# A change to a kernel

A Trainium2 kernel in raw Bass. Each change is traced through the code before it is run; then its result is given, and at the end why.

## The inputs

From the reference program:

~~~python
D_MODEL = 1024
BATCH = 1
SEQ = 512
DEPTH = 2
N_MIXERS = 2
SSM_GROUP = 16
SSM_GROUPS = D_MODEL // SSM_GROUP
SSM_STATE = 64
DT_MIN = 1e-3
DT_MAX = 1e-1
SSM_C_STD = 0.5
SB_HEADS = 16
SB_HEAD_DIM = D_MODEL // SB_HEADS
Q_BLOCK = 128
FFN_HIDDEN = -(-8 * D_MODEL // (3 * 256)) * 256
DEEPNORM_ALPHA = (2 * DEPTH) ** 0.25
DEEPNORM_BETA = (8 * DEPTH) ** -0.25
LN_EPS = 1e-5
N_SSM_LAYERS = (DEPTH + 1) // 2
N_SB_LAYERS = DEPTH // 2
A_GROUPS = 8
A_GROUP_DIM = 64
A_WIDTH = A_GROUPS * A_GROUP_DIM
A_CHUNK = 128
B_HEADS = 8
B_HEAD_DIM = 64
B_WIDTH = B_HEADS * B_HEAD_DIM
B_BRANCHES = ((128, 1), (512, 4), (2048, 16))
B_BLOCK = 128
C_HEADS = 4
C_DK = 128
C_DV = 256
C_GATE_RANK = 16
C_TAU = 16.0
C_CHUNK = 64
D_FF = 2816
CONV_W = 3
EPS = 1e-6
NEG = -1e30
N_EVEN = (DEPTH + 1) // 2
N_ODD = DEPTH // 2
EVEN_IN = 2 * A_WIDTH + 3 * B_WIDTH
ODD_IN = 2 * C_HEADS * C_DK + 2 * C_HEADS * C_DV + C_GATE_RANK
_drawn_inputs = setup_inputs
def setup_inputs(seed=0):
    out = dict(first_inputs(seed))
    for name, value in second_inputs(seed + 1).items():
        if name != "x":
            out[name + "_2"] = value
    return out
def setup_inputs(seed=0):
    import zlib
    import numpy as np
    out = dict(_drawn_inputs(seed))
    spreads = {}
    factors = {'ssm_a_re': 8.0,
     'ev_a_ln_g_2': 3.069,
     'ev_a_ln_b_2': 8.0,
     'ev_q_g_2': 8.0,
     'ev_k_g_2': 8.0,
     'ffn_conv_b_2': 6.837}
    for name, (base, spread) in spreads.items():
        noise = np.random.default_rng([zlib.crc32(name.encode()), seed]).standard_normal(out[name].shape)
        drawn = base * np.exp(spread * noise) if base else spread * noise
        out[name] = __import__('jax').numpy.asarray(drawn.astype(out[name].dtype))
    for name, factor in factors.items():
        out[name] = (out[name] * factor).astype(out[name].dtype)
    return out
~~~

## The kernel

This version passes the check below. Parts that the changes do not touch are left out, as marked.

~~~python
import math
from contextlib import ExitStack
import concourse.bass as bass
from concourse import mybir
ALU = mybir.AluOpType
ACT = mybir.ActivationFunctionType
AX = mybir.AxisListType
F32 = mybir.dt.float32
F32R = mybir.dt.float32r
I32 = mybir.dt.int32
P = 128
SEQ = 512
D = 1024
DC = D // P
# ... lines 15 to 17 left out
DEPTH = 2
ALPHA = (2 * DEPTH) ** 0.25
LN_EPS = 1e-5
RMS_EPS = 1e-6
GROUPS, GH, GP = 64, 16, 64
PAIRS = GROUPS // 2
TAU = 8
NCH = SEQ // TAU
LAGS = TAU + 1
# ... lines 27 to 39 left out
KB = 1024
# ... lines 41 to 69 left out
def build_blocks(nc, t, out):
    ST = plan_stages()
    run = list(ST)
    with ExitStack() as ctx:
# ... lines 74 to 78 left out
        def at(name, shape, offset, dtype=F32):
            return nc.alloc_sbuf_tensor_at(name, shape, dtype, offset=offset)
        def new(name, shape, dtype=F32):
# ... lines 82 to 84 left out
            here = top[0]
# ... lines 86 to 91 left out
        bank = [psum[:, i, :] for i in range(8)]
# ... lines 93 to 95 left out
        xhi, xhi_at = new("x_hi", [P, DC, SEQ], F32R)
        xlo, _ = new("x_lo", [P, DC, SEQ], F32R)
        res, res_at = new("residual", [P, DC, SEQ])
        hhi, hid_at = new("hidden_hi", [P, FC, SEQ], F32R)
        hlo, _ = new("hidden_lo", [P, FC, SEQ], F32R)
        tmp_a, tmp_at = new("tmp_a", [P, 2, SEQ])
# ... lines 102 to 111 left out
        marks, _ = new("marks", [P, 16])
# ... lines 113 to 126 left out
        d_bc, _ = new("d_rows", [P, 512])
        prm_st = at("param_rows", [NROW, P], wst_at + 12 * KB)
        conv_st = at("conv_rows", [CROW, 2, P], wst_at + 12 * KB + 512)
        small_st = at("small_rows", [SROW, P], wst_at + 12 * KB + 1536)
# ... lines 131 to 142 stand in the diff
        states = at("states", [P, NCH + 1, 2, PAIRS], whi_at)
        seg_pow = at("segment_powers", [P, 2, SEGS, 2, PAIRS], hid_at + 68 * KB)
        s_tmp = at("state_tmp", [P, SEGS * (SEGS - 1) // 2 * 2 * PAIRS], tmp_at)
        a_st = at("a_stage", [PAIRS, 3, 2 * GP], whi_at + 24 * KB)
        dt_st = at("dt_stage", [PAIRS, 2], whi_at + 26 * KB - 512)
        sp_ = at("ssm_scalars", [P, 24, PAIRS], whi_at + 26 * KB)
        lam = at("lam_powers", [P, 2, LAGS, PAIRS], whi_at + 29 * KB)
        ki = at("exp_bits", [P, PAIRS], whi_at + 29 * KB + 2304 + 256, I32)
        ll = at("lam_step", [P, 2, 2, PAIRS], whi_at + 17 * KB + 512)
        lam_neg = at("lam_powers_neg", [P, 2, LAGS, PAIRS], whi_at + 20 * KB)
        lam_rev = at("lam_powers_down", [P, 2, TAU, PAIRS], whi_at + 18 * KB)
        bt = at("b_cols", [P, 2, GH, PAIRS], wst_at)
        ct = at("c_cols", [P, 2, PAIRS, GH], wst_at + 4 * KB)
        bb = at("b_bar", [P, 2, 2 * GH, PAIRS], wst_at + 8 * KB)
        l_tmp = at("lam_tmp", [P, 2, GH, PAIRS], tmp_at)
        y_gelu = at("y_gelu", [P, 4, SEQ], tmp_at)
        x_perm = at("x_by_group", [P, 32, TAU, GH], hid_at)
# ... lines 160 to 165 left out
        drop = at("drop", [P, 2, STICK], tmp_at)
        keep = at("keep", [P, 2, STICK], hid_at + 76 * KB)
        lnp = at("ln_part", [P, STICK], tmp_at + 10 * KB)
        drop_sum = at("drop_sums", [P, 3 * P], hid_at + 86 * KB)
        after, _ = new("mask_after", [P, P])
# ... lines 171 to 226 left out
        part_done, evac_done = sem("part_done"), sem("evac_done")
# ... lines 228 to 236 left out
        w_ready, pool_link, k_done, k_copied, toe_zero, toe_ready, toe_last = (
            sem(n) for n in "w_ready pool_link k_done k_copied toe_zero toe_ready toe_last".split())
        s_in, s_copied, tr_x, xhi_done, xd_ready, scan_done = (
            sem(n) for n in "s_in s_copied tr_x xhi_done xd_ready scan_done".split())
        y_done, y_copied, tr_y, gelu_done = (sem(n) for n in "y_done y_copied tr_y gelu_done".split())
        x_ready, x_permuted = sem("x_ready"), sem("x_permuted")
# ... lines 243 to 270 left out
        def linker(eng, s):
            count = [0]
            def link(ins):
                count[0] += 1
                ins.then_inc(s, 1)
                eng.wait_ge(s, count[0])
# ... lines 277 to 286 left out
        def tile_source(name, i, half, first=0):
# ... lines 288 to 307 left out
        def tile_view(w, name, half):
            if "down" in name:
                return w[:, half, 0:DOWN_K * P].rearrange("p (k n) -> p k n", k=DOWN_K)
            return w[:, half, :].rearrange("p (k n) -> p k n", k=DC)
# ... lines 312 to 319 stand in the diff
            sp.dma_start(a_st[:, 1, :], t["ssm_a_im"][0].rearrange("(j g) p -> j (g p)", g=2)).then_inc(ld_a, 16)
            sp.dma_start(dt_st[:, :], t["ssm_log_dt"][0].rearrange("(j g) -> j g", g=2)).then_inc(ld_a, 16)
            for ri, name in enumerate(("ssm_b_re", "ssm_b_im")):
                sp.dma_start(b_st[:, ri, :], t[name][0].rearrange("(j g) p h -> j (g p h)", g=2)).then_inc(ld_b, 16)
            xv = t["x"][0].rearrange("(c s) (hf f) -> hf c s f", s=TAU, hf=2)
            for hf in range(2):
                sp.dma_start(xnat[hf * 64:hf * 64 + 64, :, :], xv[hf]).then_inc(ld_x, 16)
            for ri, name in enumerate(("ssm_c_re", "ssm_c_im")):
# ... lines 328 to 330 left out
            for hf in range(2):
                sp.dma_start(d_bc[hf * 64:hf * 64 + 64, :],
                             t["ssm_d"][:, hf * 512:hf * 512 + 512].to_broadcast([64, 512])).then_inc(ld_d, 16)
# ... lines 334 to 347 left out
            sp.wait_ge(w_ready, 8)
            sp.wait_ge(prm_copied, 1)
            sp.wait_ge(k_done, 4)
            sp.wait_ge(k_copied, 4)
            sp.wait_ge(toe_zero, 1)
# ... lines 353 to 370 left out
        def _(pool):
# ... lines 372 to 377 left out
                                    pattern=[[1, P]], channel_multiplier=-1).then_inc(consts, 1)
            link(nc.gpsimd.memset(up_to[:, :], 1.0))
            nc.gpsimd.affine_select(out=up_to[:, :], in_=up_to[:, :], compare_op=ALU.is_ge, fill=0.0, base=0,
                                    pattern=[[-1, P]], channel_multiplier=1).then_inc(consts, 1)
# ... lines 382 to 388 stand in the diff
            shape = [P, 4, LAGS, GH]
            def still():
                nc.gpsimd.tensor_tensor(pool_pad[:, :], one_col[:, :], one_col[:, :], ALU.mult)
            with pool.Fori(0, PAIRS // 4) as i:
                js = bass.ds(i * 4, 4)
                l4, neg4 = ([x[:, ri, :, js].rearrange("p k j -> p j k").unsqueeze(3).to_broadcast(shape) for ri in range(2)]
                            for x in (lam, lam_neg))
                c4 = [ct[:, ri, js, :].unsqueeze(2).to_broadcast(shape) for ri in range(2)]
# ... lines 397 to 408 left out
                nc.gpsimd.tensor_tensor(wi, wi, w_tmp[:, :, :, :], ALU.add).then_inc(w_ready, 1)
                pool.wait_ge(w_ready, i + 1)
            pool.wait_ge(toe_zero, 1)
            pool.wait_ge(k_copied, 4)
            for s in range(TOE_POOL, TAU):
# ... lines 414 to 424 left out
            def deviation_sums(n):
                pool.wait_ge(evac_done, chunk_done(n, 1))
                sum_link(nc.gpsimd.tensor_tensor(acc, res[:, 0, :], res[:, 1, :], ALU.add))
                pool.wait_ge(shift_done, n + 1)
                for c in range(1, DC - 1):
                    if c < 4:
                        pool.wait_ge(ln_shifted, n * DC + c + 1)
                    else:
                        pool.wait_ge(evac_done, chunk_done(n, c))
# ... lines 434 to 441 left out
            def square_sums(n):
                for c in range(DC - 1):
                    pool.wait_ge(evac_done, chunk_done(n, c))
# ... lines 445 to 452 left out
            pool.wait_ge(evac_done, ST["k"].evac1)
# ... lines 454 to 461 left out
            pool.wait_ge(evac_done, ST["v"].evac1)
# ... lines 463 to 479 left out
            pool.wait_ge(x_ready, 5 * DC)
# ... lines 481 to 496 left out
            pool.wait_ge(evac_done, ST["ev_vb"].evac1)
# ... lines 498 to 502 left out
            for c in range(4):
                nc.gpsimd.tensor_copy(xhi[:, c, :], u_f[:, c, :]).then_inc(gm_hi, 1)
                pool.wait_ge(gm_hi, c + 1)
                nc.gpsimd.tensor_tensor(xlo[:, c, :], u_f[:, c, :], xhi[:, c, :].bitcast(F32), ALU.subtract).then_inc(gm_ready, 1)
# ... lines 507 to 509 left out
            pool.wait_ge(x_ready, 7 * DC)
# ... lines 511 to 518 left out
            nc.gpsimd.tensor_tensor(wga_lo[:, :, :], wga[:, :, :], wga_hi[:, :, :].bitcast(F32), ALU.subtract).then_inc(wga_ready, 1)
            square_sums(7)
        @block.tensor
        def _(pe):
# ... lines 523 to 549 left out
            for b in range(8):
# ... lines 551 to 556 left out
                for n in range(8):
                    g = b * 8 + n
                    hf = g // 32
                    rows = x_perm[hf * 64:hf * 64 + 64, g % 32, :, :].rearrange("p s h -> p (s h)")
                    mm = nc.tensor.transpose(bank[b][:, n * NCH:(n + 1) * NCH], rows,
                                             ident[hf * 64:hf * 64 + 64, hf * 64:hf * 64 + 64])
                mm.then_inc(tr_u, 1)
            def x_features(f, b):
                hf = f // 4
                for s in range(TAU):
                    mm = nc.tensor.transpose(bank[b][:, s * NCH:(s + 1) * NCH],
                                             xnat[hf * 64:hf * 64 + 64, s, (f % 4) * P:(f % 4 + 1) * P],
                                             ident[hf * 64:hf * 64 + 64, hf * 64:hf * 64 + 64])
# ... lines 570 to 582 left out
            def state_inputs(n):
# ... lines 584 to 586 left out
                for jj in range(4):
                    for ri in range(2):
                        for half in range(2):
                            mm = nc.tensor.matmul(bank[4 + n % 2][half * 64:half * 64 + 64, (jj * 2 + ri) * NCH:(jj * 2 + ri + 1) * NCH],
# ... lines 591 to 637 stand in the diff
                wh, wl = tile_view(whi, name, half), tile_view(wlo, name, half)
                for k in range(kn):
                    hi, lo = wh[:, k, col:col + P], wl[:, k, col:col + P]
                    nc.tensor.matmul(dst, hi, xh[:, k0 + k, :], start=(start and k == 0), stop=False)
                    nc.tensor.matmul(dst, hi, xl[:, k0 + k, :], start=False, stop=False)
                    mm = nc.tensor.matmul(dst, lo, xh[:, k0 + k, :], start=False, stop=(stop and k == kn - 1))
                return mm
            def feature_stage(name, xh, xl, ready, shift_of=None):
                st = ST[name]
                def bank_free(i, b):
                    if st.evacs == 2:
                        pe.wait_ge(evac_done, i * 2 + (st.evac0 + b % 2 - 1))
                    else:
                        pe.wait_ge(evac_done, i * 4 + (st.evac0 + b - 3))
                pe.wait_ge(evac_done, st.evac0)
# ... lines 653 to 677 left out
            def down_stage(name, shift_of=None):
                st = ST[name]
                pe.wait_ge(evac_done, st.evac0)
                def units2(i):
                    for u in range(2):
                        pe.wait_ge(evac_done, i * 2 + (st.evac0 + u - 1))
# ... lines 684 to 704 left out
            def norm(n):
# ... lines 706 to 714 left out
                pe.wait_ge(evac_done, chunk_done(n, DC - 1))
                nc.tensor.matmul(bank[5], ones_mean[:, :], res[:, DC - 1, :], start=False, stop=True).then_inc(ln_sums, 1)
# ... lines 717 to 719 left out
            def token_stage(name, xh, xl):
                st = ST[name]
                pe.wait_ge(evac_done, st.evac0)
                with pe.Fori(0, st.iters) as i:
                    for half in range(2):
                        pe.wait_ge(wlo_done, i * 2 + (st.it0 * 2 + half + 1))
                        wh, wl = tile_view(whi, name, half), tile_view(wlo, name, half)
                        for n in range(TT):
                            pe.wait_ge(evac_done, i * 8 + (st.evac0 + 4 * half + n - 7))
                            dst = bank[4 * half + n][:, 0:256]
# ... lines 730 to 735 left out
            def stick_attention():
                pe.wait_ge(evac_done, ST["v"].evac1 - 4)
# ... lines 738 to 755 left out
                def sums(hd, h):
# ... lines 757 to 760 left out
                    for c0, c1 in ((0, 512), (512, 1024), (1024, 1280)):
                        mm = nc.tensor.matmul(flat[:, c0:c1], up_to[:, :], sp[:, c0:c1], start=True, stop=(c0 == 0),
                                              skip_group_check=True)
# ... lines 764 to 769 left out
                    for to, c0, c1 in ((REST[1] + P, 2 * P, 3 * P), (REST[0] + P, 0, 2 * P)):
                        mm = nc.tensor.matmul(flat[:, to:to + c1 - c0], ones[:, :], drop_sum[:, c0:c1], start=False, stop=True,
                                              skip_group_check=True)
                    mm.then_inc(cs_done, 1)
                def mix(hd, h, pair):
# ... lines 775 to 778 left out
                    dst = bank[7][half:half + 64, :]
# ... lines 780 to 801 left out
            def even_tables():
                pe.wait_ge(evac_done, ST["ev_v"].evac1)
# ... lines 804 to 811 left out
            def gated_mlp():
                pe.wait_ge(ws_ready, 8)
                pe.wait_ge(vn_ready, TT)
                for c in range(4):
                    if c == 3:
                        pe.wait_ge(evac_done, ST["ev_qk"].evac1)
                    for gi in range(2):
                        g = 2 * c + gi
                        dst = gm_bank[c][gi * 64:gi * 64 + 64, :]
# ... lines 821 to 832 left out
            def dilated_attention():
                pe.wait_ge(gm_copied, 4)
                pe.wait_ge(tables, 1)
                pe.wait_ge(evac_done, ST["ev_vb"].evac1)
# ... lines 837 to 886 left out
            def linear_attention():
                pe.wait_ge(evac_done, ST["od_r"].evac1)
# ... lines 889 to 914 left out
                def outputs(h):
# ... lines 916 to 918 left out
                    for dv in range(2):
                        dst = bank[4 + 2 * (h % 2) + dv]
# ... lines 921 to 944 left out
            for name in run:
# ... lines 946 to 990 left out
                elif name in ("cdown0", "cdown1"):
# ... lines 992 to 994 left out
                    else:
                        pe.wait_ge(evac_done, ST[name].evac1)
# ... lines 997 to 1008 left out
                elif name == "od_v":
                    pe.wait_ge(la_lin, GLA_HEADS)
                    token_stage(name, xhi, xlo)
                elif name == "od_r":
                    feature_stage(name, xhi, xlo, lambda k: (x_ready, 6 * DC + k + 1))
                    linear_attention()
                elif name == "od_out":
                    feature_stage(name, xhi, xlo, lambda k: (go_ready, k + 1))
                    norm(7)
        @block.scalar
        def _(act):
            act.wait_ge(tr_c, 4)
            for ri in range(2):
                for n in range(8):
                    src = bank[3 + 2 * ri + n // 4][:, (n % 4) * P:(n % 4 + 1) * P].rearrange(
                        "p (j g h) -> p j g h", g=2, h=GH)
                    for gi in range(2):
                        half = slice(gi * 64, gi * 64 + 64)
                        ins = nc.scalar.copy(ct[half, ri, n * 4:(n + 1) * 4, :], src[half, :, gi, :])
                    ins.then_inc(c_copied, 1)
            act.wait_ge(tr_prm, 1)
            nc.scalar.copy(prm[:, :], bank[7][:, 0:small0 + SROW]).then_inc(prm_copied, 1)
            act.wait_ge(trig_in, 1)
            nc.scalar.activation(sp_[:, 8, :], sp_[:, 6, :], ACT.Sin).then_inc(trig_out, 1)
            nc.scalar.activation(sp_[:, 9, :], sp_[:, 7, :], ACT.Sin).then_inc(trig_out, 1)
            for b in range(8):
                act.wait_ge(tr_u, b + 1)
                nc.scalar.copy(uu[:, b * 8:(b + 1) * 8, :],
# ... lines 1037 to 1043 stand in the diff
            def copy_states(n):
                act.wait_ge(s_in, n + 1)
                src = bank[4 + n % 2][:, :].rearrange("p (j r c) -> p r c j", j=4, r=2)
                dst = states[:, 1:NCH + 1, :, n * 4:(n + 1) * 4].rearrange("p c r j -> p r c j")
                nc.scalar.copy(dst, src).then_inc(s_copied, 1)
            for n in range(8):
                if n >= 2:
                    act.wait_ge(s_in, n - 1)
                for ri in range(2):
                    act.wait_ge(tr_v, 2 * n + ri + 4)
                    nc.scalar.copy(vt[n % 2][:, ri, :, :],
                                   bank[2 * (n % 2) + ri][:, :].rearrange("p (j n) -> p j n", j=4)).then_inc(vt_copied, 1)
                if n > 0:
                    copy_states(n - 1)
# ... lines 1058 to 1067 stand in the diff
                if n >= 4:
                    act.wait_ge(hid_ready, n - 3)
                nc.scalar.activation(y_gelu[:, n % 4, :].rearrange("p (c s) -> p s c", s=TAU),
                                     bank[n][:, :].rearrange("p (s c) -> p s c", s=TAU),
                                     ACT.Gelu_apprx_tanh).then_inc(gelu_done, 1)
            def split(it, half, wait_parts):
                act.wait_ge(w_landed[half], it * 16 + 16)
                if wait_parts is not None:
                    act.wait_ge(part_done, wait_parts)
                nc.scalar.copy(whi[:, half, :], wst[:, half, :]).then_inc(whi_done, 1)
# ... lines 1078 to 1089 left out
            def gate_stage(name, func):
                st = ST[name]
                def body(i, split_next):
                    split_next(0)
                    for u in range(2):
                        act.wait_ge(part_done, i * 4 + (st.part0 + u + 1))
                        act.wait_ge(evac_done, i * 2 + (st.evac0 + u - 1))
# ... lines 1097 to 1111 left out
            def layer_norm(n, affine):
                act.wait_ge(ln_sums, 2 * n + 1)
                nc.scalar.activation(mean_sq, bank[5], ACT.Square).then_inc(ln_m2, 1)
                nc.scalar.copy(mean, bank[5]).then_inc(ln_m2, 1)
# ... lines 1116 to 1119 left out
                for c in range(DC + 1):
                    if c < DC:
                        act.wait_ge(ln_n, n * DC + c + 1)
                        g, b = (prm[:, col + c:col + c + 1] for col in affine)
                        if n < 3:
                            nc.scalar.activation(xhi[:, c, :], res[:, c, :], ACT.Identity, bias=b, scale=g).then_inc(ln_hi, 1)
                        nc.scalar.activation(res[:, c, :], res[:, c, :], ACT.Identity, bias=b, scale=g).then_inc(ln_a, 1)
                    if n == 3 and c > 0:
# ... lines 1128 to 1130 left out
                        nc.scalar.activation(sq[:, (c - 1) % 2, :], res[:, c - 1, :], ACT.Square).then_inc(ln_sq, 1)
            def rms_norm(n):
                if n > 4:
                    m = sq_count(n)
                    act.wait_ge(evac_done, chunk_done(n, DC - 1))
                    act.wait_ge(ln_sq_used, m)
                    nc.scalar.activation(sq[:, 0, :], res[:, DC - 1, :], ACT.Square).then_inc(ln_sq, 1)
# ... lines 1138 to 1141 left out
                for c in range(DC):
                    act.wait_ge(rms_t, (n - 4) * DC + c + 1)
                    nc.scalar.copy(xhi[:, c, :], tmp_c[:, c % 2, :]).then_inc(ln_hi, 1)
# ... lines 1145 to 1147 left out
            def stick_attention():
# ... lines 1149 to 1152 left out
                def soft(hd, h, first=False):
# ... lines 1154 to 1162 left out
                    nc.scalar.copy(keep[:, hd % 2, :], z).then_inc(z_copied, 1)
# ... lines 1164 to 1178 left out
            def feature_stage(name, func, dst):
                st = ST[name]
                def body(i, split_next):
                    for half in range(2):
                        for u in range(2):
                            n = 2 * half + u
                            act.wait_ge(part_done, i * 4 + (st.part0 + n + 1))
                            nc.scalar.activation(dst[:, bass.ds(i * 4 + n, 1), :], bank[n].unsqueeze(1), func).then_inc(evac_done, 1)
                        split_next(half)
                stage_loop(name, body)
            def token_stage(name, func, dst):
                st = ST[name]
                def body(i, split_next):
                    for half in range(2):
                        for n in range(TT):
                            act.wait_ge(part_done, i * 8 + (st.part0 + 4 * half + n + 1))
                            nc.scalar.activation(dst[:, n, bass.ds(i * 512 + half * 256, 256)], bank[4 * half + n][:, 0:256],
                                                 func).then_inc(evac_done, 1)
                        split_next(half)
                stage_loop(name, body)
            def conv_stage(name):
                st = ST[name]
                layer = int(name[-1])
                def body(i, split_next):
                    split_next(0)
                    for u in range(2):
                        act.wait_ge(part_done, i * 4 + (st.part0 + u + 1))
                        act.wait_ge(evac_done, i * 2 + (st.evac0 + u - 1))
# ... lines 1207 to 1213 left out
            def even_tables():
                for n in range(2):
                    act.wait_ge(ws_tr, n + 1)
                    nc.scalar.copy(ws_t[:, 4 * n:4 * n + 4, :], bank[5 + n].rearrange("p (g s) -> p g s", g=4)).then_inc(ws_copied, 1)
# ... lines 1218 to 1221 left out
            def head_norms():
                act.wait_ge(evac_done, ST["ev_qk"].evac1)
# ... lines 1224 to 1233 left out
            def dilated_attention():
# ... lines 1235 to 1245 left out
                def copy_turned(h):
                    act.wait_ge(tr_p, h + 1)
                    act.wait_ge(pv_done, h + 1)
                    nc.scalar.copy(prob_t[:, :], psum[:, 4:7, :].rearrange("p b n -> p (b n)")[:, 0:STICK]).then_inc(pt_copied, 1)
# ... lines 1250 to 1278 left out
            def linear_attention():
# ... lines 1280 to 1290 left out
                for h in range(GLA_HEADS):
                    for dv in range(2):
                        m = 2 * h + dv
                        act.wait_ge(go_done, m + 1)
                        nc.scalar.copy(go[:, m, :], bank[4 + m % 4]).then_inc(go_copied, 1)
# ... lines 1296 to 1307 left out
            act.wait_ge(y_done, 8)
# ... lines 1309 to 1313 left out
            for name in run:
# ... lines 1315 to 1355 left out
                elif name == "od_q":
                    split_stage(name)
                    act.wait_ge(ga_done, 1)
                    nc.scalar.copy(ga_t[:, :], bank[4]).then_inc(ga_copied, 1)
# ... lines 1360 to 1375 left out
                elif name in ("cdown0", "cdown1"):
# ... lines 1377 to 1380 left out
                    else:
                        split_stage(name)
                        for n in range(2 * TT):
# ... lines 1384 to 1386 left out
                            nc.scalar.copy(out_t[:, n // 2, 512:1024], bank[n]).then_inc(go_link, 1)
# ... lines 1388 to 1397 left out
        def _(dve):
# ... lines 1399 to 1411 left out
            V.memset(marks[:, 0:1], 0.0).then_inc(evac_done, 4)
            for n, primed in enumerate((lw_done, o_ready, vt_copied, pt_copied, b_ready, pv_done, o_done, tr_v, sc_done, z_copied)):
                V.memset(marks[:, n + 1:n + 2], 0.0).then_inc(primed, 3 if primed is tr_v else 1)
# ... lines 1415 to 1418 left out
            V.tensor_copy(a_st[:, 2, :].rearrange("j (g p) -> j g p", g=2),
                          dt_st[:, :].unsqueeze(2).to_broadcast([PAIRS, 2, GP])).then_inc(a_rows, 1)
            dve.wait_ge(ld_x, 32)
            V.tensor_copy(x_perm[:, :, :, :], xnat[:, :, :].rearrange("p s (g h) -> p g s h", h=GH)).then_inc(x_permuted, 1)
# ... lines 1423 to 1457 left out
            for ri in range(2):
                V.tensor_copy(bt[:, ri, :, :], bank[1 + ri][:, :].rearrange("p (h j) -> p h j", h=GH)).then_inc(b_copied, 1)
# ... lines 1460 to 1464 left out
            def cmul(o, a, b, tmp):
# ... lines 1466 to 1469 left out
                tt(o[0], o[0], tmp[0], ALU.subtract)
# ... lines 1471 to 1477 left out
            for k in range(TAU):
                V.tensor_copy(lam_rev[:, :, k, :], lam[:, :, TAU - 1 - k, :])
            V.tensor_copy(ll[:, 0, :, :], lam[:, 0, TAU:TAU + 1, :].to_broadcast([P, 2, PAIRS]))
            V.tensor_copy(ll[:, 1, 0, :], lam[:, 1, TAU, :])
            V.tensor_scalar(lam_neg[:, :, :, :], lam[:, :, :, :], -1.0, 0.0, ALU.mult, ALU.add)
            V.tensor_scalar(ll[:, 1, 1, :], lam[:, 1, TAU, :], -1.0, 0.0, ALU.mult, ALU.add).then_inc(lam_ready, 1)
# ... lines 1484 to 1494 left out
            tt(s(14), s(14), s(15), ALU.subtract)
            tt(s(17), s(14), s(12), ALU.mult)
            cmul([bb[:, ri, 0:GH, :] for ri in range(2)], [bt[:, ri, :, :] for ri in range(2)],
# ... lines 1498 to 1509 stand in the diff
                    n = i * 2 + buf
                    js = bass.ds(i * 8 + buf * 4, 4)
                    lv = [lam_rev[:, ri, :, js].rearrange("p k j -> p j k").unsqueeze(3).to_broadcast(shape)
                          for ri in range(2)]
                    bv = [bb[:, ri, 0:GH, js].rearrange("p h j -> p j h").unsqueeze(2).to_broadcast(shape) for ri in range(2)]
                    o = [v_buf[:, buf, ri, :, :].rearrange("p j (k h) -> p j k h", k=TAU) for ri in range(2)]
# ... lines 1516 to 1521 left out
                    V.tensor_tensor(o[0], o[0], v_tmp[:, 0], ALU.subtract)
# ... lines 1523 to 1535 left out
            scan(V.memset(states[:, 0, :, :], 0.0))
# ... lines 1537 to 1557 left out
            V.memset(marks[:, 11:12], 0.0).then_inc(scan_done, 1)
            dve.wait_ge(xd_ready, 1)
            def put_gelu(n):
# ... lines 1561 to 1564 left out
                V.tensor_tensor(hlo[:, f, :], y_gelu[:, n % 4, :], hhi[:, f, :].bitcast(F32), ALU.subtract).then_inc(hid_ready, 1)
            for b in range(8):
                dve.wait_ge(y_done, b + 1)
                y = xnat[:, :, (b // 2) * P:(b // 2 + 1) * P].rearrange("p s (g h) -> p g s h", g=8)[:, b % 2::2, :, :]
                V.tensor_tensor(y, bank[b][:, :].rearrange("p (g s h) -> p g s h", g=4, s=TAU), y, ALU.add).then_inc(y_copied, 1)
            def split(it, half):
                dve.wait_ge(whi_done, it * 2 + half + 1)
                V.tensor_tensor(wlo[:, half, :], wst[:, half, :], whi[:, half, :].bitcast(F32),
                                ALU.subtract).then_inc(wlo_done, 1)
# ... lines 1574 to 1588 left out
            def put_hidden(src, m, count):
                V.tensor_copy(hhi[:, bass.ds(m, 1), :], src).then_inc(zhi_done, 1)
                dve.wait_ge(zhi_done, count)
                V.tensor_tensor(hlo[:, bass.ds(m, 1), :], src, hhi[:, bass.ds(m, 1), :].bitcast(F32),
                                ALU.subtract).then_inc(hid_ready, 1)
            def gate_stage(name, m0):
                st = ST[name]
                def body(i, split_next):
                    split_next(0)
                    for u in range(2):
                        dve.wait_ge(part_done, i * 4 + (st.part0 + u + 3))
                        dve.wait_ge(act_out, i * 2 + (st.pair0 - DC + u + 1))
                        V.tensor_tensor(tmp_b[:, u, :], bank[2 + u][:, :], tmp_a[:, u, :], ALU.mult).then_inc(evac_done, 1)
                        dve.wait_ge(evac_done, i * 2 + (st.evac0 + u + 1))
                        put_hidden(tmp_b[:, u:u + 1, :], i * 2 + (m0 + u), i * 2 + (st.pair0 + u + 1))
                    split_next(1)
# ... lines 1605 to 1611 stand in the diff
            def square(n, c):
                if c < 4:
                    dve.wait_ge(ln_shifted, n * DC + c + 1)
                else:
                    dve.wait_ge(evac_done, chunk_done(n, c))
                if c == DC - 1:
                    dve.wait_ge(acc_link, acc_count(n - 1) + 3)
                V.tensor_tensor(dev_slot[c], res[:, c, :], res[:, c, :], ALU.mult).then_inc(dev_sq, 1)
            def shift(n):
# ... lines 1621 to 1633 stand in the diff
                    dve.wait_ge(part_done, st.part0 + c + 1)
                    if n < 4 and c >= 4:
                        dve.wait_ge(ln_shifted, n * DC + c + 1)
                    residual(bank[c % 4], c, n)
# ... lines 1638 to 1643 left out
            def down_stage(name, n=None):
# ... lines 1645 to 1655 left out
                looped = st.iters // 2 if n is not None and n < 4 else st.iters - 2
# ... lines 1657 to 1659 left out
                if n is not None and n < 4:
# ... lines 1661 to 1670 left out
            def pass_split(n):
                dve.wait_ge(acc_link, acc_count(n))
                V.memset(marks[:, 15:16], 0.0).then_inc(wlo_done, 1)
            def norm(n):
                dve.wait_ge(ln_m2, 2 * n + 1)
                dve.wait_ge(ln_sums, 2 * n + 2)
                V.tensor_tensor(variance, bank[6], mean_sq, ALU.subtract).then_inc(ln_var, 1)
                dve.wait_ge(ln_m2, 2 * n + 2)
                def centre(c):
                    V.tensor_tensor(res[:, c, :], res[:, c, :], mean, ALU.subtract).then_inc(ln_xc, 1)
# ... lines 1681 to 1683 left out
                for c in range(DC + 2):
                    if c < DC:
# ... lines 1686 to 1689 left out
                        V.tensor_tensor(res[:, c, :], res[:, c, :], rstd_ln, ALU.mult).then_inc(ln_n, 1)
# ... lines 1691 to 1694 left out
                    if n < 3 and c >= 2:
                        m = c - 2
                        dve.wait_ge(ln_a, n * DC + m + 1)
                        V.tensor_tensor(xlo[:, m, :], res[:, m, :], xhi[:, m, :].bitcast(F32), ALU.subtract).then_inc(x_ready, 1)
            def copy_stage(name, dst, scale):
                st = ST[name]
                def body(i, split_next):
                    for half in range(2):
                        for u in range(2):
                            n = 2 * half + u
                            dve.wait_ge(part_done, i * 4 + (st.part0 + n + 1))
                            V.tensor_scalar(dst[:, bass.ds(i * 4 + n, 1), :], bank[n].unsqueeze(1), scale, 0.0,
                                            ALU.mult, ALU.add).then_inc(evac_done, 1)
                        split_next(half)
                stage_loop(name, body)
            def token_stage(name, dst, hold=False):
                st = ST[name]
                def body(i, split_next):
                    for half in range(2):
                        for n in range(TT):
                            dve.wait_ge(part_done, i * 8 + (st.part0 + 4 * half + n + 1))
                            V.tensor_copy(dst[:, n, bass.ds(i * 512 + half * 256, 256)],
                                          bank[4 * half + n][:, 0:256]).then_inc(evac_done, 1)
# ... lines 1718 to 1720 left out
            def stick_attention():
# ... lines 1722 to 1734 left out
                def log_weights(hd, h):
                    for part in range(2):
                        dve.wait_ge(cs_done, h * 2 + (part + 1))
                        w = keep[:, hd % 2, STICK_PARTS[part]]
                        V.tensor_tensor(w, w, cs[:, STICK_PARTS[part]], ALU.subtract).then_inc(lw_done, 1)
                def put_pair(p):
                    dve.wait_ge(o_done, p * 2 + 3)
                    V.tensor_copy(hhi[:, bass.ds(p, 1), :], bank[7].unsqueeze(1)).then_inc(o_hi, 1)
                    dve.wait_ge(o_hi, p + 1)
                    V.tensor_tensor(hlo[:, bass.ds(p, 1), :], bank[7].unsqueeze(1), hhi[:, bass.ds(p, 1), :].bitcast(F32),
                                    ALU.subtract).then_inc(o_ready, 1)
# ... lines 1746 to 1756 left out
            def rms(n, gcol):
                dve.wait_ge(act_link, 2 * n + 2)
                first = (n - 4) * DC
                for c in range(DC + 1):
                    if 2 <= c < DC:
                        dve.wait_ge(x_ready, n * DC + c - 1)
# ... lines 1763 to 1767 left out
                    if c >= 1:
                        m = c - 1
                        dve.wait_ge(ln_hi, 3 * DC + first + m + 1)
                        V.tensor_tensor(xlo[:, m, :], tmp_c[:, m % 2, :], xhi[:, m, :].bitcast(F32), ALU.subtract).then_inc(x_ready, 1)
# ... lines 1772 to 1776 left out
            def conv_stage(name):
# ... lines 1778 to 1780 left out
                def body(i, split_next):
# ... lines 1782 to 1789 left out
                    for u in range(2):
                        dve.wait_ge(part_done, i * 4 + (st.part0 + u + 3))
                        dve.wait_ge(act_out, i * 2 + (st.pair0 - DC + u + 1))
                        V.tensor_tensor(tmp_b[:, u, :], bank[2 + u], tmp_a[:, u, :], ALU.mult).then_inc(evac_done, 1)
                        dve.wait_ge(evac_done, i * 2 + (st.evac0 + u + 1))
# ... lines 1795 to 1797 left out
            def put_x(src, m, hi_sem, ready, count):
                V.tensor_copy(xhi[:, bass.ds(m, 1), :], src).then_inc(hi_sem, 1)
                dve.wait_ge(hi_sem, count)
                V.tensor_tensor(xlo[:, bass.ds(m, 1), :], src, xhi[:, bass.ds(m, 1), :].bitcast(F32),
                                ALU.subtract).then_inc(ready, 1)
            link = linker(dve, ev_link)
            def gate_norm():
                dve.wait_ge(evac_done, ST["ev_v"].evac1)
# ... lines 1806 to 1808 left out
                V.memset(marks[:, 14:15], 0.0).then_inc(gv_var, 1)
                dve.wait_ge(gv_rstd, 1)
                for n in range(TT):
                    V.tensor_scalar(gv_t[:, n, :], gv_t[:, n, :], gv_mv[:, n, 0:1], gv_rs[:, n:n + 1],
                                    ALU.subtract, ALU.mult).then_inc(gv_scaled, 1)
            def gated_mlp():
# ... lines 1815 to 1819 left out
                for c in range(4):
                    dve.wait_ge(gm_done, c + 1)
                    V.tensor_tensor(mixed[:, c % 2, :].rearrange("p (n t) -> p n t", n=TT),
                                    gm_bank[c].rearrange("p (n t) -> p n t", n=TT),
                                    mix_bias[:, c, :].unsqueeze(1).to_broadcast([P, TT, P]), ALU.add).then_inc(step_link, 1)
# ... lines 1825 to 1907 left out
            def linear_attention():
# ... lines 1909 to 1912 left out
                def states_of(h):
# ... lines 1914 to 1919 left out
                    for n in range(GLA_CHUNKS - 1):
                        hf, m, a = n % 2, n // 4, (n // 2) % 2
# ... lines 1922 to 2030 left out
~~~

## The check

Each version is built for the chip and then run in the instruction-level simulator with its race detector on. The run must end, and the outputs must be finite and agree with the reference within bounds. A version can fail by a data race, a semaphore race, a deadlock, NaN or inf, wrong values, a read of memory that it has not written, or a refusal by the build. The simulator fills memory that was never written with NaN and refuses most reads of bytes that still belong to an earlier tile.

## Change 1, to the kernel above

~~~diff
--- before.py
+++ after.py
@@ -131,12 +131,13 @@
         xnat = at("x_natural", [P, TAU, 512], hid_at + 72 * KB)
         w_re = at("cl_re", [P, PAIRS, LAGS, GH], hid_at)
         w_im = at("cl_im_neg", [P, PAIRS, LAGS, GH], hid_at + 18 * KB)
-        toe = at("toeplitz", [P, GROUPS, P], hid_at + 36 * KB)
+        toe = at("toeplitz", [P, 4, TAU, 16, GH], hid_at + 36 * KB)
         v_tmp = at("v_tmp", [P, 2, 4, TAU, GH], hid_at + 68 * KB)
         uu = at("u_chunks", [P, GROUPS, NCH], res_at)
         vt = [at("bl_rows0", [P, 2, 4, P], wst_at), at("bl_rows1", [P, 2, 4, P], tmp_at + 8 * KB)]
         v_buf = at("bl_piece", [P, 2, 2, 4, TAU * GH], tmp_at)
-        k_rows = at("k_rows", [P, 16, P], tmp_at + 8 * KB)
+        k_rows = at("k_rows", [P, TAU, 16, GH], tmp_at + 8 * KB)
+        x_f = at("x_feat", [P, DC, SEQ], xhi_at)
         w_tmp = at("w_tmp", [P, 4, LAGS, GH], tmp_at + 13 * KB + 512)
         b_st = at("b_stage", [PAIRS, 2, 2 * GP * GH], whi_at)
         c_st = at("c_stage", [P, 2, 8, 2, GP], whi_at + 16 * KB)
@@ -312,8 +313,8 @@
         TOE_POOL = 5 * TAU // 8
         def toeplitz_rows(eng, s, done):
             for q in range(4):
-                eng.dma_start(toe[s * GH:(s + 1) * GH, (q // 2) * 32 + q % 2:(q // 2) * 32 + 32:2, s * GH:P],
-                              k_rows[q * 32:q * 32 + GH, :, 0:P - s * GH]).then_inc(done, 16)
+                eng.dma_start(toe[s * GH:(s + 1) * GH, q, s:TAU, :, :],
+                              k_rows[q * 32:q * 32 + GH, 0:TAU - s, :, :]).then_inc(done, 16)
         @block.sync
         def _(sp):
             sp.dma_start(a_st[:, 0, :], t["ssm_a_re"][0].rearrange("(j g) p -> j (g p)", g=2)).then_inc(ld_a, 16)
@@ -382,7 +383,7 @@
             pool.wait_ge(mask_ones, 1)
             nc.gpsimd.affine_select(out=chunk_mask[:, :], in_=chunk_mask[:, :], compare_op=ALU.is_ge, fill=0.0, base=0,
                                     pattern=[[1, P]], channel_multiplier=-1).then_inc(consts, 1)
-            nc.gpsimd.memset(toe[:, :, :], 0.0).then_inc(toe_zero, 1)
+            nc.gpsimd.memset(toe[:, :, :, :, :], 0.0).then_inc(toe_zero, 1)
             pool.wait_ge(c_copied, 16)
             pool.wait_ge(lam_ready, 1)
             pool.wait_ge(tr_u, 8)
@@ -591,47 +592,57 @@
                                                   vt[n % 2][:, ri, jj, half * 64:half * 64 + 64], uu[:, 2 * (4 * n + jj) + half, :],
                                                   start=True, stop=True)
                 mm.then_inc(s_in, 1)
+            pe.wait_ge(xhi_done, DC)
             for n in range(8):
                 v_rows(n)
                 if n > 0:
                     state_inputs(n - 1)
             state_inputs(7)
             pe.wait_ge(s_copied, 8)
-            for b in range(4):
-                pe.wait_ge(w_ready, 4 + b + 1)
-                for q in range(4):
+            for b0 in (0, 2):
+                pe.wait_ge(w_ready, 4 + b0 + 2)
+                for swap in range(2):
                     for s in range(4):
-                        g = (q // 2) * 32 + 2 * (b * 4 + s) + q % 2
-                        j, half = g // 2, (g % 2) * 64
                         for ri, w in enumerate((w_re, w_im)):
-                            mm = nc.tensor.matmul(bank[4 + b][q * 32:q * 32 + 32, s * P:(s + 1) * P],
-                                                  bb[half:half + 64, ri, :, j], w[half:half + 64, j, 0:TAU, :], start=(ri == 0), stop=(ri == 1))
-                mm.then_inc(k_done, 1)
-            def y_parts(b):
-                for hf in range(2):
-                    for s in range(4):
-                        yield hf * 32 + (b // 2) * 8 + 2 * s + b % 2, bank[b][hf * 64:hf * 64 + 64, s * P:(s + 1) * P]
+                            for q in range(4):
+                                b = b0 + ((q % 2) ^ swap)
+                                g = (q // 2) * 32 + 2 * (b * 4 + s) + q % 2
+                                j, half = g // 2, (g % 2) * 64
+                                mm = nc.tensor.matmul(bank[4 + b][q * 32:q * 32 + 32, s * P:(s + 1) * P],
+                                                      bb[half:half + 64, ri, :, j], w[half:half + 64, j, 0:TAU, :],
+                                                      start=(ri == 0), stop=(ri == 1))
+                mm.then_inc(k_done, 2)
+            def y_part(b, s, hf):
+                return hf * 32 + (b // 2) * 8 + 2 * s + b % 2, bank[b][hf * 64:hf * 64 + 64, s * P:(s + 1) * P]
+            def toe_of(g):
+                return toe[:, g // 32 * 2 + g % 2, :, g % 32 // 2, :]
             pe.wait_ge(s_copied, 8)
             pe.wait_ge(k_copied, 4)
             pe.wait_ge(toe_ready, TOE_POOL * 4 * 16)
             pe.wait_ge(toe_last, (TAU - TOE_POOL) * 4 * 16)
             for b in range(8):
-                for n, (g, dst) in enumerate(y_parts(b)):
-                    nc.tensor.matmul(dst, uu[:, g, :], toe[:, g, :], start=(n % 4 == 0), stop=False, skip_group_check=True)
+                for s in range(4):
+                    for hf in range(2):
+                        g, dst = y_part(b, s, hf)
+                        nc.tensor.matmul(dst.rearrange("p (t h) -> p t h", h=GH), uu[:, g, :], toe_of(g), start=(s == 0),
+                                         stop=False, skip_group_check=True)
             def y_features(n):
                 pe.wait_ge(y_copied, n // 2 * 2 + 2)
                 x_features((n % 2) * 4 + n // 2, n).then_inc(tr_y, 1)
             pe.wait_ge(scan_done, 1)
-            for b in range(8):
-                for g, dst in y_parts(b):
-                    j, half = g // 2, (g % 2) * 64
+            for b0 in range(0, 8, 2):
+                for s in range(4):
                     for ri, w in enumerate((w_re, w_im)):
-                        mm = nc.tensor.matmul(dst, states[half:half + 64, 0:NCH, ri, j], w[half:half + 64, j, 1:LAGS, :],
-                                              start=False, stop=(ri == 1), skip_group_check=True)
-                mm.then_inc(y_done, 1)
-                if b >= 3 and b % 2 == 1:
-                    y_features(b - 3)
-                    y_features(b - 2)
+                        for b in (b0, b0 + 1):
+                            for hf in range(2):
+                                g, dst = y_part(b, s, hf)
+                                j, half = g // 2, (g % 2) * 64
+                                mm = nc.tensor.matmul(dst, states[half:half + 64, 0:NCH, ri, j], w[half:half + 64, j, 1:LAGS, :],
+                                                      start=False, stop=(ri == 1), skip_group_check=True)
+                mm.then_inc(y_done, 2)
+                if b0 >= 2:
+                    y_features(b0 - 2)
+                    y_features(b0 - 1)
             y_features(6)
             y_features(7)
             def products(dst, name, half, col, kn, xh, xl, k0, start, stop):
@@ -1037,7 +1048,7 @@
                                bank[b][:, :].rearrange("p (g c) -> p g c", g=8)).then_inc(u_copied, 1)
             def x_high(f):
                 act.wait_ge(tr_x, f + 1)
-                nc.scalar.copy(xhi[:, f, :].rearrange("p (c s) -> p s c", s=TAU),
+                nc.scalar.copy(x_f[:, f, :].rearrange("p (c s) -> p s c", s=TAU),
                                bank[f][:, :].rearrange("p (s c) -> p s c", s=TAU)).then_inc(xhi_done, 1)
             for f in range(DC):
                 x_high(f)
@@ -1058,10 +1069,10 @@
             copy_states(7)
             for b in range(4):
                 act.wait_ge(k_done, b + 1)
-                if b == 2:
+                if b == 0:
                     act.wait_ge(w_ready, 8)
-                nc.scalar.copy(k_rows[:, b * 4:(b + 1) * 4, :],
-                               bank[4 + b][:, :].rearrange("p (g n) -> p g n", g=4)).then_inc(k_copied, 1)
+                nc.scalar.copy(k_rows[:, :, b * 4:(b + 1) * 4, :],
+                               bank[4 + b][:, :].rearrange("p (g t h) -> p t g h", g=4, t=TAU)).then_inc(k_copied, 1)
             nc.scalar.preload_act_table(ACT.Gelu_apprx_tanh)
             def gelu(n):
                 act.wait_ge(tr_y, n + 1)
@@ -1498,12 +1509,7 @@
                  [s(16 + ri).unsqueeze(1).to_broadcast([P, GH, PAIRS]) for ri in range(2)],
                  [l_tmp[:, ri, :, :] for ri in range(2)])
             link(V.tensor_copy(bb[:, :, GH:2 * GH, :], bb[:, :, 0:GH, :]))
-            for f in range(DC):
-                dve.wait_ge(xhi_done, f + 1)
-                V.tensor_tensor(xlo[:, f, :].rearrange("p (c s) -> p s c", s=TAU),
-                                bank[f][:, :].rearrange("p (s c) -> p s c", s=TAU),
-                                xhi[:, f, :].bitcast(F32).rearrange("p (c s) -> p s c", s=TAU),
-                                ALU.subtract).then_inc(x_ready, 1)
+            V.memset(marks[:, 11:12], 0.0).then_inc(x_ready, DC)
             shape = [P, 4, TAU, GH]
             with dve.Fori(0, 4) as i:
                 for buf in range(2):
@@ -1605,7 +1611,9 @@
                 stage_loop(name, body)
             def residual(bank_, m, n):
                 here = res[:, bass.ds(m, 1), :]
-                if n is None or n > 4:
+                if n == 0 and m < 4:
+                    V.scalar_tensor_tensor(here, x_f[:, m:m + 1, :], ALPHA, bank_.unsqueeze(1), ALU.mult, ALU.add).then_inc(evac_done, 1)
+                elif n is None or n > 4:
                     V.tensor_tensor(here, here, bank_.unsqueeze(1), ALU.add).then_inc(evac_done, 1)
                 else:
                     V.scalar_tensor_tensor(here, here, ALPHA, bank_.unsqueeze(1), ALU.mult, ALU.add).then_inc(evac_done, 1)
@@ -1621,13 +1629,14 @@
                 dve.wait_ge(shift_done, n + 1)
                 dve.wait_ge(evac_done, chunk_done(n, 3))
                 for c in range(DC):
-                    V.scalar_tensor_tensor(res[:, c, :], bank[4], -1.0 / (2 * P * (1.0 if c < 4 else ALPHA)), res[:, c, :],
+                    before = x_f[:, c, :] if n == 0 and c >= 4 else res[:, c, :]
+                    V.scalar_tensor_tensor(res[:, c, :], bank[4], -1.0 / (2 * P * (1.0 if c < 4 else ALPHA)), before,
                                            ALU.mult, ALU.add).then_inc(ln_shifted, 1)
                     if 1 <= c <= 4:
                         square(n, c - 1)
             def out_stage(name, n):
                 st = ST[name]
-                if n < 4:
+                if 0 < n < 4:
                     for c in range(DC):
                         link(V.tensor_tensor(res[:, c, :], xhi[:, c, :].bitcast(F32), xlo[:, c, :].bitcast(F32), ALU.add))
                 for c in range(DC):
~~~

### Trace

1. The hunks in diff order:
 - `toe` is reshaped to [P, 4, TAU, 16, GH] and `k_rows` to [P, TAU, 16, GH]. `x_f` is a new F32 name at `xhi_at`.
 - `toeplitz_rows` indexes by quarter q, lag and slot.
 - Pool's memset of `toe` becomes five-dimensional.
 - PE gains `xhi_done >= DC`. The K matmuls run over bank pairs with a `swap`, with `k_done` +2. The Toeplitz and state products are reordered, with `y_done` +2.
 - ACT `x_high` writes `x_f`. The `w_ready` wait moves to b == 0, and the K copy is transposed.
 - DVE loses the eight `xlo` subtractions, and a memset adds DC to `x_ready`.
 - `residual`, `shift` and `out_stage` take x from `x_f` for n == 0.

2. Sizes. `toe` is 4·8·16·16·4 bytes = 32 KiB, at hid+36..68 KiB, and `v_tmp` starts at 68. `k_rows` is 8·16·16·4 = 8 KiB, as before. `x_f` is 8·512·4 = 16 KiB, exactly `xhi`. Nothing grows.

3. Does the new Toeplitz index agree from end to end? PE uses `g = (q // 2) * 32 + 2 * (b * 4 + s) + q % 2`, so slot = b*4+s. `toe_of(g)` reads q' = g//32*2+g%2 and slot g%32//2. For q=3, b=2, s=1, g = 32+18+1 = 51; then q' = 2+1 = 3 and slot = 19//2 = 9 = 2*4+1. For g=0 both are 0; for g=63, q=3 and slot 15. The ACT copy puts bank column g*128+t*16+h at `k_rows[:, t, b*4+g, h]`. The DMA for s=5 moves lags 0..2 to t = 5..7, all slots; s=0 moves 0..7; s=7 moves lag 0 to t=7. That is K[t-s], as in the old columns s*GH:P. The moving operand is 8 runs of 16, and dst is split as (t h), the same order. Both sides have 128 elements, so the index agrees.

4. Is the memset of five dimensions legal? It is a partition dimension plus four free ones, and the Trainium skill's SBUF page describes an operand as one start address with step/count pairs in a 4-D layout, with partitions counted separately. Four free dimensions fit, and here they are contiguous. The DMA slices have a partition and three dimensions, the last three contiguous.

5. `k_rows` occupies tmp+8..16 KiB. `w_tmp` sits at tmp+13.5..15.75 KiB, and `vt[1]` at tmp+8..12 KiB. Formerly b=0,1 wrote 8..12 KiB and only b>=2 touched `w_tmp`. Now every b writes across all lags, so b=0 reaches `w_tmp`. `if b == 0: act.wait_ge(w_ready, 8)` precedes the first copy. `vt[1]` is last read by `state_inputs(7)`, and `copy_states(7)` waited for its `s_in`. Pool produces `w_ready` without waiting for these copies, so ACT cannot form a cycle here.

6. K matmuls: which w blocks are needed? For b0=0 the highest j is 16+4+3 = 23, Pool iteration 5, count 6 = 4+0+2. For b0=2, j reaches 31, count 8. Each wait matches. `k_done` goes 0, 2, 4 after the last matmul of each pair; ACT's waits 1..4 and SP's 4 are met.

7. Can a `start` clear an open sum? Within one swap, quarter q keeps one bank; its sequence is s0 ri0, s0 ri1, s1 ri0 and so on. Each sum on a bank × quadrant closes before the next start there. Quarters 0 and 2 are open together in one bank, but the outputs cover partitions 0-31 and 64-95. The skill's PSUM page states that groups in different quadrants of one bank are independent, and each output is exactly 32 partitions, so no clear crosses. Whether the group check is just as fine-grained is not printed; this stays a small risk.

8. Row tiles: q even uses rows 0-63, q odd rows 64-127. Neighbouring q values fall in different banks. At the turn of `swap`, q3 (half 1, bank b0+1, quadrant 3) meets q0 (half 0, bank b0+1, quadrant 0): same bank, different quadrants, where the collisions measured on the PSUM page are per bank × quadrant. No printed pair shares both from different row tiles next to each other.

9. Toeplitz products: for each (b, hf), s=0 starts and s=1..3 write disjoint columns with bits cleared, hence overwrite. The two hf halves are separate quadrant pairs. State products: half = (g%2)*64 = (b%2)*64, so b0 and b0+1 use different row tiles and different banks. All have start False and add to the first part. `y_done` goes 2, 4, 6, 8. After b0=2, `y_features(0)` waits `y_copied >= 2`, which DVE reaches after `y_done` 2. After b0=6, `y_features(4)` and `(5)` wait for 6, reached from `y_done` 6. No cycle.

10. Removed DVE block: what did it order? It was the last reader of banks 0..7 before `v_rows` and `state_inputs`. Now ACT is, and `pe.wait_ge(xhi_done, DC)` stands before `v_rows(0)`. ACT's eight copies need only `tr_x`, which PE issued earlier, so there is no cycle. DVE's next writes are `v_buf` at tmp+0..8 KiB and `v_tmp` at hid+68..72 KiB. `l_tmp` shares tmp but is DVE's own and linked. `xnat` at hid+72 KiB is modified by DVE only after `y_done`, issued by PE after its transposes. `x_ready` still ends at DC, so later thresholds such as 5*DC hold. `marks[:, 11:12]` is written again by DVE for `scan_done`, much later on the same queue with links between; a column nobody is shown reading.

11. `x_f` readers. For n=0, m<4, `residual` computes ALPHA*x_f + bank into `res`, which held `uu`; `part_done` follows all uses of `uu` on PE. ACT's writes reach DVE through `xhi_done`, PE and `part_done`. For c>=4, `shift` writes `res[c] = bank4*k + x_f`, then the main loop waits `ln_shifted >= c+1` and the else branch scales that `res`. With k = -1/(2P·ALPHA), this equals the old arithmetic. Does anything read `res[4..7]` before `shift`? Pool's early sum takes only res 0 and 1, matching 2P; its later reads wait for `ln_shifted` or `evac_done`. PE's part of lines 706-714 is left out.

12. Does ACT overwrite `x_f` too soon? `layer_norm` writes `xhi` after `ln_n`, which DVE raises after all n=0 reads. Other n keep the sum: `0 < n < 4` still runs it for the later `out_stage`. `link` counts inside its closure, so fewer links keep the waits consistent. `xlo` is first needed after norm 0 writes it. With n None, `n == 0 and m < 4` stops before comparing a loop register.

13. Weighing: the riskiest new access is the transposed `k_rows` copy over `w_tmp`, closed by `w_ready >= 8` at b == 0. Next is reuse of the x banks, closed by `xhi_done >= DC`. What remains is the group check's treatment of two open groups in one bank. The forecast is a pass.

Verdict before the run: it passes the check (chance of passing: 77 in 100).

### Result

The version passed the check. It also gave the right result on a Trainium2 chip.

## Why change 1 passed

A near version read memory that it had not written, or went out of bounds:

~~~text
RuntimeError: Attempt to read data for sbuf tensor residual_54 (id: 12) accessed memory that's potentially conflicting with
  - u_chunks_79 (line 80, 
~~~

From that version to this one:

~~~diff
--- before.py
+++ after.py
@@ -1612,5 +1612,5 @@
             def residual(bank_, m, n):
                 here = res[:, bass.ds(m, 1), :]
-                if n == 0:
+                if n == 0 and m < 4:
                     V.scalar_tensor_tensor(here, x_f[:, m:m + 1, :], ALPHA, bank_.unsqueeze(1), ALU.mult, ALU.add).then_inc(evac_done, 1)
                 elif n is None or n > 4:
@@ -1630,5 +1630,6 @@
                 dve.wait_ge(evac_done, chunk_done(n, 3))
                 for c in range(DC):
-                    V.scalar_tensor_tensor(res[:, c, :], bank[4], -1.0 / (2 * P * (1.0 if c < 4 else ALPHA)), res[:, c, :],
+                    before = x_f[:, c, :] if n == 0 and c >= 4 else res[:, c, :]
+                    V.scalar_tensor_tensor(res[:, c, :], bank[4], -1.0 / (2 * P * (1.0 if c < 4 else ALPHA)), before,
                                            ALU.mult, ALU.add).then_inc(ln_shifted, 1)
                     if 1 <= c <= 4:
~~~

The weak place is where x comes from in the first residual. `out_stage` no longer builds x into `res` for n = 0 (`0 < n < 4`), and `uu` ("u_chunks") lies at `res_at`, so until DVE writes a chunk, that part of `res` still holds `u_chunks` data. Every first read of x must therefore name `x_f`.

Chunks 0 to 3 first meet x in `residual`, which reads `x_f[:, m:m + 1, :]` under `n == 0 and m < 4`. Chunks 4 to 7 first meet it in `shift`, before their residual: `dve.wait_ge(ln_shifted, n * DC + c + 1)`. There `before = x_f[:, c, :] if n == 0 and c >= 4 else res[:, c, :]` supplies x and writes `res`. `residual` then takes its else branch and scales the shifted `res`.

The near version had `if n == 0:` and read `res[:, c, :]` in `shift` for every c. Its message says a read of "residual_54" conflicts with "u_chunks_79"; the only read of `res` that the repair replaces is the one in `shift` for c >= 4, which the loop reaches first at c = 4. That version's residual would also have recomputed chunks 4 to 7 from `x_f` and lost the shift (not run to that point).

The rule, that most reads under one name of bytes last held by another tile are refused, comes from the check and the message. The chip run is reported separately as right.

The trace in hindsight. The forecast was right. Step 11 decided it: it splits the chunks at 4, has `shift` take x from `x_f` for c >= 4, and follows the `ln_shifted` wait into the else branch. Those are the lines that separate this version from the near one. Step 13 ranks the `k_rows` copy as riskiest; the near run shows a failure at a read of `res` that had to name `x_f`, which step 11 had already closed.



The pass settles the doubt of steps 7 and 13 about two groups open in one bank on different quadrants: the simulator accepted it. Step 10 on the removed block's banks, the first need of `xlo` in step 12, and PE's part of the norm in step 11 rest on left-out lines.

To carry over. When a change stops building a value in a buffer that shares bytes with an older tile, list for each chunk the first instruction that reads the value, because different chunks may first read it in different functions, and check that each names the new source.
